# A change to a kernel

A Trainium2 kernel in raw Bass. Each change is traced through the code before it is run; then its result is given, and at the end why.

## The inputs

From the reference program:

~~~python
D_MODEL = 1024
BATCH = 1
SEQ = 256
DEPTH = 2
EPS = 1e-6
MLA_HEADS = 8
MLA_Q_LORA = 256
MLA_KV_LORA = 128
MLA_NOPE = 128
MLA_ROPE = 64
MLA_V = 128
MLA_QK = MLA_NOPE + MLA_ROPE
MLA_IN = MLA_Q_LORA + MLA_KV_LORA + MLA_ROPE
ROPE_THETA = 10000.0
Q_BLOCK = 128
MLSTM_HEADS = 8
MLSTM_V = D_MODEL // MLSTM_HEADS
MLSTM_QK = MLSTM_V // 2
MLSTM_QK_TOT = MLSTM_HEADS * MLSTM_QK
MLSTM_V_TOT = MLSTM_HEADS * MLSTM_V
MLSTM_IN = 2 * MLSTM_QK_TOT + MLSTM_V_TOT + D_MODEL + 2 * MLSTM_HEADS
MLSTM_CHUNK = 64
CONV_W = 4
GATE_CAP = 15.0
D_FF = 7 * D_MODEL // 2
N_EXPERTS = 8
TOP_K = 2
N_EVEN = (DEPTH + 1) // 2
N_ODD = DEPTH // 2
GRID_W = 64
HEAD_DIM = 64
ATT_Q_HEADS = 8
ATT_KV_HEADS = 2
ATT_Q_W = ATT_Q_HEADS * HEAD_DIM
ATT_KV_W = ATT_KV_HEADS * HEAD_DIM
HY_WIDTH = 512
HY_ORDER = 2
HY_BANDS = 16
HY_EMB = 1 + 2 * HY_BANDS
HY_FFN = 64
HY_FAST_DECAY = 0.3
HY_SLOW_DECAY = 1.5
HY_TARGET = 1e-2
GLA_HEADS = 4
GLA_DK = 64
GLA_DV = 128
GLA_RANK = 16
GLA_NORMALIZER = 16.0
def setup_inputs(seed=0):
    out = dict(first_inputs(seed))
    for name, value in second_inputs(seed + 1).items():
        if name != "x":
            out[name + "_2"] = value
    return out
def setup_inputs(seed=0):
    import zlib
    import numpy as np
    out = dict(_drawn_inputs(seed))
    spreads = {}
    factors = {'ln_mix_2': 2.943,
     'attn_qnorm_2': 8.0,
     'attn_knorm_2': 8.0,
     'hy_b1_2': 4.5,
     'hy_b2_2': 3.09,
     'hy_b3_2': 2.774,
     'hy_freq_2': 7.449,
     'gla_b_lr_2': 2.712,
     'gla_onorm_2': 6.929,
     'ln_x_2': 8.0,
     'ln_mem_2': 8.0,
     'x_qnorm_2': 8.0,
     'x_knorm_2': 8.0,
     'ln_mlp_2': 3.54}
    for name, (base, spread) in spreads.items():
        noise = np.random.default_rng([zlib.crc32(name.encode()), seed]).standard_normal(out[name].shape)
        drawn = base * np.exp(spread * noise) if base else spread * noise
        out[name] = jnp.asarray(drawn.astype(out[name].dtype))
    for name, factor in factors.items():
        out[name] = (out[name] * factor).astype(out[name].dtype)
    return out
~~~

## The kernel

This version passes the check below. Parts that the changes do not touch are left out, as marked.

~~~python
import math
from contextlib import ExitStack, contextmanager
import numpy as np
import concourse.bass as bass
from concourse import mybir
F32 = mybir.dt.float32
BF16 = mybir.dt.bfloat16
F32R = mybir.dt.float32r
I32 = mybir.dt.int32
U32 = mybir.dt.uint32
ALU = mybir.AluOpType
ACT = mybir.ActivationFunctionType
AX = mybir.AxisListType
P = 128
T = 256
TT = T // P
D = 1024
KD = D // P
EPS = 1e-6
# ... lines 20 to 22 left out
CAP = P
NE = 8
NJOB = NE + 4
UNIT = 256
NEG = -1e30
def constants():
    c = {}
    eye = np.eye(P, dtype=np.float32)
# ... lines 31 to 42 left out
    c["rot16"] = rotation(16)
    for g in range(2):
        e = np.zeros((P, P), np.float32)
        e[64 * g + i % 64, i] = 1.0
# ... lines 47 to 53 stand in the diff
    sel = np.zeros((NJOB, NJOB, P), np.float32)
    sel[np.arange(NJOB), np.arange(NJOB), :] = 1.0
    c["row_select"] = sel.reshape(NJOB, -1)
    c["earlier"] = (i[:, None] < i[None, :]).astype(np.float32)
# ... lines 58 to 75 left out
    cs = np.stack([np.cos(a), np.sin(a)])
# ... lines 77 to 83 left out
        self.kt, self.cols = ap.shape[1], ap.shape[2]
        self.loads = loads or [(lambda t: t, ap)]
class Stream:
# ... lines 87 to 108 left out
    def weights(self, w, cols, parts=1):
        for c in range(0, w.shape[1], cols):
            self.add(Slab(w[:, c:min(c + cols, w.shape[1])].rearrange("(k p) n -> p k n", p=P), parts))
def program(nc, A, out):
# ... lines 113 to 119 left out
        def vector(self, f):
            f(nc.vector)
# ... lines 122 to 126 left out
    def stage(*names):
# ... lines 128 to 137 left out
    def sb(c, name, shape, dt=F32):
        return c.enter_context(nc.sbuf_tensor(f"{name}_{nc.next_id()}", shape, dt))
    class Steps:
        def __init__(self, engine, sem):
            self.engine, self.sem, self.n = engine, sem, 0
        def did(self, inst):
            self.n += 1
            inst.then_inc(self.sem, 1)
            return self.n
        def settle(self, n=None):
            self.engine.wait_ge(self.sem, self.n if n is None else n)
    with ctx:
        ctx.enter_context(nc.allow_non_contiguous_dma(reason="small vectors"))
        ps = ctx.enter_context(nc.psum_tensor("ps", [P, 8, 512], F32))
# ... lines 152 to 157 left out
        w_hi = sb(ctx, "w_hi", [P, NHI, 2048], F32R)
        xh = sb(ctx, "x_hi", [P, KD, T], F32R)
        xl = sb(ctx, "x_lo", [P, KD, T], F32R)
# ... lines 161 to 167 stand in the diff
        zeros = sb(ctx, "zeros", [P, 512], BF16)
        junk = sb(ctx, "junk", [P, 8])
        eye = K["eye"]
        landed = [nc.alloc_semaphore(name=f"slab_landed{s}", num=100 + s) for s in range(NSLOT)]
        w_hi_done, w_lo_done, w_used, x_in, eye_in, early_in, rows_in, late_in, memory_in, spectra_in, spectra_out, cleared, routed_in = (
# ... lines 173 to 175 left out
        def bank(b):
            return ps[:, b, :]
        def flat(x):
            return x.rearrange("p a n -> p (a n)")
        def wide(x, n):
            return x.unsqueeze(1).broadcast_to([P, n, x.shape[1]])
        stream = Stream()
        cursor = {"next": 0, "hi": 0, "lo": 0}
        def rows(w):
# ... lines 185 to 198 left out
        for s in range(2):
# ... lines 200 to 204 left out
                return lambda t: t[:, k, 512:768].rearrange("p (h n) -> p h n", h=4)
            stream.add(Slab(w, 3, loads=[(nope_part(k), heads[:, k, :, 0:128]) for k in range(2)] + [(rope_part(k), heads[:, k, :, 128:192]) for k in range(2)]))
# ... lines 207 to 213 stand in the diff
        spectra_dram = [[nc.dram_tensor(f"spectra_{l}_{o}", (P, 2048), F32).ap() for o in range(2)] for l in range(2)]
        stream.start_section()
# ... lines 216 to 284 left out
        def linear(srcs, items, extra=(), pool=None, hooks={}, side_banks=0):
# ... lines 286 to 292 left out
            NB = 8 - side_banks - (1 if normed and side_banks == 0 else 0)
# ... lines 294 to 435 left out
            def f(engine, b, more):
                src = b[:, 0:dst.shape[1] * dst.shape[2]].rearrange("p (a n) -> p a n", a=dst.shape[1])
                return nc.vector.tensor_copy(dst, src)
            return f
        def scale_to(dst, rs):
            def f(engine, b, more):
                m = dst.shape[1]
                return nc.vector.tensor_tensor(dst, b[:, 0:m * T].rearrange("p (a n) -> p a n", a=m), wide(rs[:, :], m), ALU.mult)
            return f
        def scale_rows_to(dst, rcol):
            def f(engine, b, more):
                w = dst.shape[2]
                return nc.vector.tensor_tensor(dst, b[:, 0:TT * w].rearrange("p (t n) -> p t n", t=TT), rcol[:, :].unsqueeze(2).broadcast_to([P, TT, w]), ALU.mult)
            return f
        def add_to(dst):
            def f(engine, b, more):
                return nc.vector.tensor_tensor(dst, dst, b.rearrange("p (a n) -> p a n", a=dst.shape[1]), ALU.add)
            return f
        def fm(cols, out_, engine="dve"):
            return ("fm", cols, None, engine, out_)
        def tm(lo, width, out_, engine="dve"):
# ... lines 457 to 462 stand in the diff
            with ExitStack() as c, stage("squared", "summed", "shifted", "rooted", "inverted", "scaled") as \
                    (block, squared, summed, shifted, rooted, inverted, scaled):
                sq = squares or [sb(c, "squares", [P, part[0].shape[1], T]) for part in parts]
# ... lines 466 to 473 left out
                def _(act):
                    for i, (src, groups, mat, width, gain, dst) in enumerate(parts):
                        act.activation(sq[i][:, :, :], src, ACT.Square).then_inc(squared, 1)
# ... lines 477 to 505 left out
        def transposes(items, needs=None):
# ... lines 507 to 522 left out
                def _(act):
                    for g in range(0, len(items), 2):
                        act.wait_ge(turned, g + 1)
                        dst, b = outs(g)
                        act.activation(dst, b, ACT.Copy).then_inc(act_out, 1)
# ... lines 528 to 537 left out
                def _(pe):
                    for k in range(n):
                        pe.matmul(bank(k)[:, 0:T], rot[:, :], src[:, k, :], start=True, stop=True).then_inc(swapped, 1)
# ... lines 541 to 554 left out
                def _(pe):
                    for i, (m, src, dst) in enumerate(pairs):
                        pe.matmul(bank(i)[:, 0:T], m, src, start=True, stop=True).then_inc(made, 1)
                @block.vector
                def _(dve):
                    for i, (m, src, dst) in enumerate(pairs):
                        dve.wait_ge(made, i + 1)
                        dve.tensor_copy(dst, bank(i)[:, 0:T]).then_inc(outed, 1)
        def attention(heads, scale, causal, qs=None):
# ... lines 564 to 621 left out
                                op = dve.tensor_tensor(s[:, q, q * P:(q + 1) * P], s[:, q, q * P:(q + 1) * P], K["causal_add"][:, :], ALU.add)
# ... lines 623 to 698 left out
                rs = sb(c, "root", [P, T])
# ... lines 700 to 798 left out
        def experts(gate, up, down, routed, after):
            RJ, RB, CB, htm_hi, htm_lo, jobs, row_number, col_number = routed
            W, G, NS, R, KH = 512, 7, 7, 6, 4
# ... lines 802 to 874 left out
                        def weights(i, kt):
                            pe.wait_ge(lo_done, SLABS * j + i + 1)
                            return (x.rearrange("p (k n) -> p k n", k=kt) for x in (his[i % R], low[i % NS]))
# ... lines 878 to 1031 left out
                    def _(pe):
                        for t in range(4):
                            pe.matmul(bank(t)[:, 0:T], wlr[:, t // 2, t % 2 * P:(t % 2 + 1) * P], lr[:, :], start=True, stop=True).then_inc(made, 1)
# ... lines 1035 to 1174 left out
                            dve.tensor_tensor(am[:, j % 3, :], bank(j % 3)[:, 0:2 * P], K["gla_keep"][:, :], ALU.mult).then_inc(masked, 1)
                    @block.scalar
                    def _(act):
                        for j, (h, tt) in enumerate(U):
                            act.wait_ge(summed, j + 1)
                            act.activation(o[:, h, tt * P:(tt + 1) * P], bank(3 + j % 3)[:, 0:P], ACT.Copy).then_inc(outed, 1)
# ... lines 1181 to 1183 left out
                    def _(dve):
                        dve.tensor_tensor(flat(og[:, :, :]), flat(og[:, :, :]), flat(o[:, :, :]), ALU.mult).then_inc(gated, 1)
# ... lines 1186 to 1197 left out
                        def _(pool):
                            pool.memset(h2[64:65, :, :], 1.0).then_inc(one, 1)
# ... lines 1200 to 1230 left out
                sc = sb(c, "scale", [P, 512])
# ... lines 1232 to 1366 left out
                def _(act):
                    for o in range(2):
                        act.wait_ge(turned, o + 1)
                        act.activation(u[:, 0, :], turn_bank(o, 0), ACT.Copy).then_inc(act_out, 1)
# ... lines 1371 to 1406 left out
        def layer(l):
# ... lines 1408 to 1410 left out
            with ExitStack() as c:
                oa, oh_, og = (sb(c, n, [P, 4, T]) for n in ("o_attn", "o_hyena", "o_gla"))
                rs, rcol = sb(c, "root", [P, T]), sb(c, "root_column", [P, TT])
                x = Source(res[:, :, :], gain=gain_of("ln_mix", 8 * l), width=D, rs=rs, rcol=rcol)
                with ExitStack() as c1:
                    hc = sb(c1, "hy_convolved", [P, 12, T])
                    with ExitStack() as c2:
                        hy = sb(c2, "hy", [P, 12, T + 2])
                        def pad(pool):
                            pool.memset(hy[:, :, 0:1], 0.0).then_inc(cleared, 1)
# ... lines 1421 to 1427 stand in the diff
                                        act.activation(hc[:, k, :], hy[:, k, 0:T], ACT.Copy, scale=hconv(0, k)).then_inc(more["first_tap"], 1)
# ... lines 1429 to 1435 stand in the diff
                                        for k in (2 * j, 2 * j + 1):
                                            if t == 1:
                                                dve.wait_ge(more["first_tap"], k + 1)
                                            else:
                                                dve.wait_ge(more["second_tap"], k + 1)
                                            dve.scalar_tensor_tensor(out=hc[:, k, :], in0=hy[:, k, t:t + T], scalar=hconv(t, k), in1=hc[:, k, :],
                                                                     op0=ALU.mult, op1=ALU.add).then_inc(more["second_tap" if t == 1 else "convolved"], 1)
                            return f
                        hooks = {}
# ... lines 1445 to 1451 left out
                with ExitStack() as c1:
# ... lines 1453 to 1455 left out
                    with ExitStack() as c2:
                        aq, av = sb(c2, "aq", [P, 5, T]), sb(c2, "av", [P, TT, P])
                        def open_gate(k):
                            def f(act, more):
                                act.activation(og[:, 2 * k:2 * k + 2, :], og[:, 2 * k:2 * k + 2, :], ACT.Silu).then_inc(more["gate_open"], 1)
                            return f
                        items = pairs_of(0, [scale_to(aq[:, 0:2, :], rs), scale_to(aq[:, 2:4, :], rs)])
# ... lines 1463 to 1470 left out
                        with ExitStack() as c3:
                            turn_q, turn_k = sb(c3, "turn_q", [P, P]), sb(c3, "turn_k", [P, P])
                            cos_q, cos_k = sb(c3, "cos_q", [P, T]), sb(c3, "cos_k", [P, T])
                            sq = sb(c3, "squares", [P, 5, T])
# ... lines 1475 to 1479 left out
                                    dve.tensor_scalar(turn_[:, :], K["rot16"][:, :], vector(g, l), None, ALU.mult).then_inc(more["tables"], 1)
                                    dve.tensor_scalar(cos_[:, :], axial_cos, vector(g, l), None, ALU.mult).then_inc(more["tables"], 1)
                            def side_square(first, n, evicted):
                                def f(act, more):
                                    act.wait_ge(more["emptied"], evicted)
                                    act.activation(sq[:, first:first + n, :], aq[:, first:first + n, :], ACT.Square).then_inc(more["squared"], 1)
# ... lines 1486 to 1551 left out
                tmp = sb(c, "gated", [P, 2, 2, T])
# ... lines 1553 to 1580 left out
            with ExitStack() as c:
                q, k_, v = sb(c, "q", [P, 8, T]), sb(c, "k", [P, 8, T]), sb(c, "v", [P, TT, D])
                qs = sb(c, "q_scale", [P, TT, 4])
                rs, rs_m, rcol_m = sb(c, "root", [P, T]), sb(c, "root_memory", [P, T]), sb(c, "root_memory_column", [P, TT])
                with ExitStack() as c1:
# ... lines 1586 to 1632 left out
                    def side_shift_k(h):
                        def f(dve, more):
# ... lines 1635 to 1637 left out
                            dve.tensor_scalar(rk[:, h % 2, :], bank(7)[:, h % 2 * T:(h % 2 + 1) * T], 1.0 / 256, EPS, ALU.mult, ALU.add).then_inc(more["shifted_k"], 1)
                        return f
                    def side_root_k(h):
                        def f(act, more):
                            act.wait_ge(more["shifted_k"], h + 1)
                            act.activation(rk[:, h % 2, :], rk[:, h % 2, :], ACT.Sqrt).then_inc(more["rooted_k"], 1)
                        return f
                    def side_scale_k(h):
                        def f(dve, more):
                            dve.wait_ge(more["rooted_k"], h + 1)
                            dve.reciprocal(rk[:, h % 2, :], rk[:, h % 2, :]).then_inc(more["inverted_k"], 1)
                            dve.wait_ge(more["inverted_k"], h + 1)
                            dve.wait_ge(more["gained"], 1)
                            for k in range(2):
# ... lines 1652 to 1662 stand in the diff
                        hooks["pe", h + 3] = side_sum_q(h)
                    hooks["dve", 7] = side_scale_q
                    hooks["act", 6] = side_square(k_, 0, 4)
                    hooks["act", 7] = both(side_root_q, side_square(k_, 1, 5))
# ... lines 1667 to 1691 left out
        where = {}
# ... lines 1693 to 1718 left out
        vectors = sb(ctx, "vectors", [P, 3, P])
# ... lines 1720 to 1727 left out
        def vector(name, i, n=1, rows_=P):
            r = where[name] + i
            return vectors[0:rows_, which[name], r:r + n]
        def gain_of(name, first):
            return lambda k: vector(name, first + k)
        with ExitStack() as c:
            cos = sb(c, "cos", [P, T])
            sin = sb(c, "sin", [P, T])
            K["row_select"] = sb(c, "row_select", list(CONST["row_select"].shape))
            K["earlier"] = sb(c, "earlier", list(CONST["earlier"].shape))
            row_table = sb(c, "row_table", [P, 3, P])
# ... lines 1739 to 1767 left out
                    def _(pool):
                        pool.memset(row_table[:, :, :], 0.0).then_inc(cleared, 1)
                        pool.memset(ones[:, :], 1.0).then_inc(set_, 1)
                        pool.memset(zeros[:, :], 0.0).then_inc(set_, 1)
# ... lines 1772 to 1801 left out
                        st.did(dve.tensor_scalar(ang[:, 1, :], posf[:, :], K["inv_freq"][:, 0:1], None, ALU.mult)); st.settle()
# ... lines 1803 to 1807 left out
            with ExitStack() as c1:
                lat = sb(c1, "latents", [P, 4, T])
                rs = sb(c1, "root", [P, T])
# ... lines 1811 to 1817 left out
                rs_q, rs_kv, rcol = sb(c1, "root_q", [P, T]), sb(c1, "root_kv", [P, T]), sb(c1, "root_column", [P, TT])
# ... lines 1819 to 1823 left out
                items = []
# ... lines 1825 to 1833 left out
                for h in range(8):
                    lo = h % 2 * 64
# ... lines 1836 to 1839 left out
            mlp(Source(res[:, :, :], gain=gain_of("norm_ffn", 0)), True, 3584)
            with ExitStack() as c1:
                NH = 8
# ... lines 1843 to 1971 stand in the diff
                RB = sb(cm, "rank_rows", [P, NJOB, T])
                CB = sb(cm, "share_rows", [P, NJOB, T])
# ... lines 1974 to 1977 left out
                    hn = sb(c1, "normed", [P, KD, T])
                    htm = sb(c1, "by_token", [P, TT, D])
# ... lines 1980 to 1985 left out
                        def _(act):
                            act.activation(htm_hi[:, :, :], htm[:, :, :], ACT.Copy).then_inc(hi, 1)
                        @block.vector
                        def _(dve):
                            dve.wait_ge(hi, 1)
                            dve.tensor_tensor(flat(htm_lo[:, :, :]), flat(htm[:, :, :]), flat(htm_hi[:, :, :]).bitcast(F32), ALU.subtract).then_inc(lo, 1)
# ... lines 1992 to 1998 left out
                        def _(pool):
                            pool.iota(number[:, :], [[1, NE]], base=0, channel_multiplier=0, allow_small_or_imprecise_dtypes=True).then_inc(numbered, 1)
                            pool.iota(row_number[:, :], [[1, CAP]], base=0, channel_multiplier=0, allow_small_or_imprecise_dtypes=True).then_inc(numbered, 1)
                            pool.iota(col_number[:, :], [[0, 1]], base=0, channel_multiplier=1, allow_small_or_imprecise_dtypes=True).then_inc(numbered, 1)
# ... lines 2003 to 2061 left out
                        def _(act):
                            act.wait_ge(differed, 2)
                            act.activation(gg[:, :, 1:2], gg[:, :, 0:1], ACT.Exp).then_inc(expd, 1)
# ... lines 2065 to 2075 left out
        with ExitStack() as c:
            w1s, w2s = sb(c, "hy_w1", [33, 2, 64]), sb(c, "hy_w2", [64, 2, 64])
            w3s = [sb(c, "hy_w3", [65, 2048]) for _ in range(2)]
            sp = nc.sync
            cm = ExitStack()
            m_tm = sb(cm, "m_tm", [P, TT, D])
            sp.dma_start(m_tm[:, :, :], A["mem_2"][0].rearrange("(t p) d -> p t d", p=P)).then_inc(memory_in, 16)
            loads = 0
            for name in ("hy_pos", "hy_window", "dft"):
                sp.dma_start(K[name][:, :], A["c_" + name]).then_inc(spectra_in, 16)
                loads += 1
            for l in range(2):
                for dst, src in ((w1s[:, l, :], A["hy_w1_2"][l]), (w2s[:, l, :], A["hy_w2_2"][l]), (w3s[l][0:64, :], A["hy_w3_2"][l]),
                                 (w3s[l][64:65, :], A["hy_b3_2"][l].rearrange("(a n) -> a n", a=1))):
                    sp.dma_start(dst, src).then_inc(spectra_in, 16)
                    loads += 1
# ... lines 2092 to 2098 stand in the diff
                    loads += 1
            for i in range(BEFORE_MOE + AHEAD, len(stream.slabs)):
                fetch(sp, i)
            with stage("cleared_") as (block, cleared_):
                @block.gpsimd
                def _(pool):
                    pool.memset(wlr_all[:, :, :, :], 0.0).then_inc(cleared, 1)
# ... lines 2106 to 2117 left out
                def _(act):
                    act.dma_start(out[0].rearrange("(t p) d -> p t d", p=P), y[:, :, :]).then_inc(stored, 16)
                    act.wait_ge(stored, 16)
REDUCE_STEPS = 6
def reduce_angle(dve, st, ang, turns, out):
    magic = 1.5 * 2.0 ** 23
    two_pi = 2 * math.pi
    c1 = float(np.float32(6.28125))
    c2 = float(np.float32(two_pi - c1))
    c2 = float(np.float32(np.round(c2 * 2 ** 20) / 2 ** 20))
# ... lines 2128 to 2130 left out
    st.did(dve.scalar_tensor_tensor(out=out, in0=turns, scalar=-c1, in1=ang, op0=ALU.mult, op1=ALU.add)); st.settle()
    st.did(dve.scalar_tensor_tensor(out=out, in0=turns, scalar=-c2, in1=out, op0=ALU.mult, op1=ALU.add)); st.settle()
    st.did(dve.scalar_tensor_tensor(out=out, in0=turns, scalar=-c3, in1=out, op0=ALU.mult, op1=ALU.add)); st.settle()
# ... lines 2134 to 2138 left out
    arrays, A = {}, {}
# ... lines 2140 to 2142 left out
        A[name] = nc.dram_tensor(f"in_{name}_dram", a.shape, mybir.dt.from_np(a.dtype), kind="ExternalInput").ap()
# ... lines 2144 to 2147 left out
~~~

## The check

Each version is built for the chip and then run in the instruction-level simulator with its race detector on. The run must end, and the outputs must be finite and agree with the reference within bounds. A version can fail by a data race, a semaphore race, a deadlock, NaN or inf, wrong values, a read of memory that it has not written, or a refusal by the build. The simulator fills memory that was never written with NaN and refuses most reads of bytes that still belong to an earlier tile. The race detector takes semaphore waits and drains, with what follows from them, as order. Queue order serves between TensorE's matmuls and transposes, except in the row-tile case below; on another engine it does not order a compute instruction's write after an earlier compute instruction's read, whatever the distance. It also counts as data races, when nothing orders them, two engines on one PSUM bank and 32-partition quadrant, reads included; two matmuls from different row tiles of one tiling mode into one bank and quadrant; and two Pool instructions in which different Q7 cores both read or both write the same 16 partitions, the cores being counted from each operand's start partition. A wait on an engine's compute instruction covers its earlier compute instructions. Most reads of SBUF or PSUM bytes last written under another tensor's name are refused, padding included.

## Change 1, to the kernel above

~~~diff
--- before.py
+++ after.py
@@ -47,7 +47,7 @@
         c[f"twice{g}"] = e
     c["causal_add"] = np.where(i[None, :] <= i[:, None], 0.0, NEG).astype(np.float32)
     t = np.arange(T)
-    c["keep_st"] = (i[:, None] <= i[None, :]).astype(np.float32)
+    c["later"] = np.where(i[:, None] <= t[None, :], 0.0, -NEG).astype(np.float32)
     same = i[:, None] // 64 == i[None, :] // 64
     c["gla_keep"] = np.stack([same & (i[:, None] <= i[None, :]), same & (i[:, None] > i[None, :])], 1).astype(np.float32).reshape(P, -1)
     c["chunk_start"] = np.tile((t % 64 != 0).astype(np.float32)[None, :], (P, 1))
@@ -161,7 +161,7 @@
         x_hi, x_lo = xh, xl
         res = sb(ctx, "res", [P, KD, T])
         K = {}
-        ALWAYS = ("eye", "blocks64", "rot32", "rot16", "twice0", "twice1", "causal_add", "keep_st", "gla_keep", "inv_freq")
+        ALWAYS = ("eye", "blocks64", "rot32", "rot16", "twice0", "twice1", "causal_add", "later", "gla_keep", "inv_freq")
         for name in ALWAYS:
             K[name] = sb(ctx, name, list(CONST[name].shape))
         ones = sb(ctx, "ones", [P, P])
@@ -207,7 +207,8 @@
         stream.weights(A["mla_w_kvb"][0], 2048, 8)
         stream.weights(A["mla_w_out"][0], 256)
         mlp_weights(A["ffn_w_gate"][0], A["ffn_w_up"][0], A["ffn_w_down"][0], 3584)
-        stream.weights(A["mlstm_w_in"][0], 256)
+        for lo, hi in ((0, 1024), (3072, 3088), (1024, 3072)):
+            stream.weights(A["mlstm_w_in"][0][:, lo:hi], 256)
         stream.weights(A["mlstm_w_out"][0], 256)
         stream.weights(A["moe_router"][0], NE)
         BEFORE_MOE = len(stream.slabs)
@@ -457,6 +458,11 @@
             return ("tm", lambda w, k: w[:, k, lo:lo + width], width, engine, out_)
         def pairs_of(src, dsts):
             return [(src, [fm([0, P], f)]) for f in dsts]
+        def both(*fs):
+            def f(engine, more):
+                for g in fs:
+                    g(engine, more)
+            return f
         def residual():
             return pairs_of(0, [add_to(res[:, k:k + 2, :]) for k in range(0, KD, 2)])
         def rmsnorm(parts, squares=None, means=None):
@@ -1421,7 +1427,7 @@
                             pool.memset(hy[:, :, T + 1:T + 2], 0.0).then_inc(cleared, 1)
                         def first_tap(*slabs):
                             def f(act, more):
-                                act.wait_ge(cleared, 4 + 2 * l)
+                                act.wait_ge(cleared, 6 + 2 * l)
                                 for j in slabs:
                                     act.wait_ge(more["emptied"], j + 1)
                                     for k in (2 * j, 2 * j + 1):
@@ -1429,7 +1435,7 @@
                             return f
                         def other_taps(*slabs):
                             def f(dve, more):
-                                dve.wait_ge(cleared, 4 + 2 * l)
+                                dve.wait_ge(cleared, 6 + 2 * l)
                                 for j in slabs:
                                     dve.wait_ge(more["emptied"], j + 1)
                                     for t in (1, 2):
@@ -1652,11 +1658,6 @@
                                 dve.scalar_tensor_tensor(out=k_[:, 2 * h + k, :], in0=k_[:, 2 * h + k, :], scalar=gain[:, k:k + 1], in1=rk[:, h % 2, :],
                                                          op0=ALU.mult, op1=ALU.mult).then_inc(more["scaled_k"], 1)
                         return f
-                    def both(*fs):
-                        def f(engine, more):
-                            for g in fs:
-                                g(engine, more)
-                        return f
                     hooks = {("dve", 0): side_gain}
                     for h in range(4):
                         hooks["act", h + 2] = side_square(q, h, h)
@@ -1843,129 +1844,205 @@
                 og = sb(c1, "out_gate", [P, 8, T])
                 v = sb(c1, "v", [P, TT, D])
                 qk = sb(c1, "qk", [P, 8, T])
-                gi, gf = sb(c1, "gi", [8, T]), sb(c1, "gf", [8, T])
                 gtm = sb(c1, "gates_by_token", [P, TT, 16])
                 rs, rcol = sb(c1, "root", [P, T]), sb(c1, "root_column", [P, TT])
-                one8 = sb(c1, "one8", [8, T])
-                bb = sb(c1, "bias15", [8, 2])
-                B_neg, u, M, em = (sb(c1, n, [8, T]) for n in ("B_neg", "u", "M", "em"))
+                W3 = T + P
+                gt = sb(c1, "weights", [P, NH, W3])
+                emT = sb(c1, "floor_by_token", [P, NH, TT])
                 gate_b = vector("gate_b", 0, 2, 8)
                 conv_w = lambda j, k: vector("conv_w", 8 * j + k)
                 with ExitStack() as c2:
                     raw = sb(c2, "qk_raw", [P, 8, 3 + T])
-                    def pad(pool):
-                        pool.memset(raw[:, :, 0:3], 0.0)
+                    one8 = sb(c2, "one8", [8, T])
+                    bb = sb(c2, "bias15", [8, 2])
+                    B_neg, u, M, em = (sb(c2, n, [8, T]) for n in ("B_neg", "u", "M", "em"))
+                    uT = sb(c2, "u_by_token", [P, NH, TT])
+                    sel = K["row_select"][0:8, 0:8 * P].rearrange("p (h n) -> p h n", h=8)
+                    def prepare(pool):
+                        pool.memset(raw[:, :, 0:3], 0.0).then_inc(cleared, 1)
+                        pool.memset(one8[:, :], 1.0).then_inc(cleared, 1)
                     x = Source(res[:, :, :], gain=gain_of("norm_mix", 8), width=D, rs=rs, rcol=rcol)
                     items = pairs_of(0, [scale_to(raw[:, 2 * k:2 * k + 2, 3:3 + T], rs) for k in range(4)])
+                    items.append((0, [tm(0, 16, scale_rows_to(gtm[:, :, :], rcol))]))
                     items += [(0, [tm(0, 256, scale_rows_to(v[:, :, k * 256:(k + 1) * 256], rcol))]) for k in range(4)]
                     def open_gate(k):
                         def f(act, more):
                             act.activation(og[:, 2 * k:2 * k + 2, :], og[:, 2 * k:2 * k + 2, :], ACT.Sigmoid).then_inc(more["gate_open"], 1)
                         return f
                     items += [(0, [fm([0, P], scale_to(og[:, 2 * k:2 * k + 2, :], rs))], open_gate(k)) for k in range(4)]
-                    items.append((0, [tm(0, 16, scale_rows_to(gtm[:, :, :], rcol))]))
-                    linear([x], items, ("gate_open",), pad)
-                    transposes([([(gtm[:, t, 0:8], t * P) for t in range(TT)], gi[:, :]), ([(gtm[:, t, 8:16], t * P) for t in range(TT)], gf[:, :]),
-                                ([(row_table[:, 1, :], 0)], vectors[:, 1, :]), ([(row_table[:, 2, :], 0)], vectors[:, 2, :])], (late_in, 16 * n_late_loads))
-                    with stage("conv_step", "convolved", "smooth", "step", "bias_ready", "tanhed", "forget", "last_scan", "floor") as \
-                            (block, conv_step, convolved, smooth, step, bias_ready, tanhed, forget, last_scan, floor):
-                        @block.vector
-                        def _(dve):
-                            st = Steps(dve, step)
-                            dve.tensor_scalar(bb[:, :], gate_b, 1.0 / 15.0, None, ALU.mult).then_inc(bias_ready, 1)
-                            st.did(dve.memset(one8[:, :], 1.0))
-                            cs = Steps(dve, conv_step)
-                            for j in range(4):
-                                for k in range(8):
-                                    src, acc = raw[:, k, j:j + T], qk[:, k, :]
-                                    if j == 0:
-                                        cs.did(dve.tensor_scalar(acc, src, conv_w(0, k), None, ALU.mult))
+                    def first_tap(s):
+                        def f(act, more):
+                            act.wait_ge(cleared, 3)
+                            act.wait_ge(more["emptied"], s + 1)
+                            for k in (2 * s, 2 * s + 1):
+                                act.activation(qk[:, k, :], raw[:, k, 0:T], ACT.Copy, scale=conv_w(0, k)).then_inc(more["tapped"], 1)
+                        return f
+                    def other_taps(s):
+                        def f(dve, more):
+                            dve.wait_ge(cleared, 3)
+                            for j in (1, 2, 3):
+                                for k in (2 * s, 2 * s + 1):
+                                    if j == 1:
+                                        dve.wait_ge(more["tapped"], k + 1)
                                     else:
-                                        cs.settle(8 * (j - 1) + k + 1)
-                                        inst = dve.scalar_tensor_tensor(out=acc, in0=src, scalar=conv_w(j, k), in1=acc, op0=ALU.mult, op1=ALU.add)
-                                        if j == 3:
-                                            inst.then_inc(convolved, 1)
-                                        else:
-                                            cs.did(inst)
-                            dve.wait_ge(forget, 2)
-                            st.settle()
-                            st.did(dve.tensor_tensor_scan(B_neg[:, :], one8[:, :], gf[:, :], 0.0, ALU.mult, ALU.add)); st.settle()
-                            st.did(dve.scalar_tensor_tensor(out=u[:, :], in0=gi[:, :], scalar=15.0, in1=B_neg[:, :], op0=ALU.mult, op1=ALU.add)); st.settle()
-                            st.did(dve.tensor_tensor_scan(M[:, :], one8[:, :], u[:, :], 0.0, ALU.mult, ALU.max)); st.settle()
-                            dve.tensor_tensor(em[:, :], B_neg[:, :], M[:, :], ALU.subtract).then_inc(last_scan, 1)
-                        @block.scalar
-                        def _(act):
-                            act.wait_ge(bias_ready, 1)
-                            act.activation(gf[:, :], gf[:, :], ACT.Tanh, bias=bb[:, 1:2], scale=1.0 / 15.0).then_inc(tanhed, 1)
-                            act.activation(gi[:, :], gi[:, :], ACT.Tanh, bias=bb[:, 0:1], scale=1.0 / 15.0).then_inc(tanhed, 1)
-                            act.wait_ge(tanhed, 2)
-                            act.activation(gf[:, :], gf[:, :], ACT.Exp, scale=-15.0).then_inc(forget, 1)
-                            act.wait_ge(forget, 1)
-                            act.activation(gf[:, :], gf[:, :], ACT.Ln, bias=1.0).then_inc(forget, 1)
-                            act.wait_ge(last_scan, 1)
-                            act.activation(em[:, :], em[:, :], ACT.Exp).then_inc(floor, 1)
-                            for k in range(8):
-                                act.wait_ge(convolved, k + 1)
-                                act.activation(qk[:, k, :], qk[:, k, :], ACT.Silu, bias=vector("conv_b", k)).then_inc(smooth, 1)
+                                        dve.wait_ge(more["convolved"], 6 * s + 2 * (j - 2) + k % 2 + 1)
+                                    dve.scalar_tensor_tensor(out=qk[:, k, :], in0=raw[:, k, j:j + T], scalar=conv_w(j, k), in1=qk[:, k, :],
+                                                             op0=ALU.mult, op1=ALU.add).then_inc(more["convolved"], 1)
+                        return f
+                    def smooth(s):
+                        def f(act, more):
+                            for k in (2 * s, 2 * s + 1):
+                                act.wait_ge(more["convolved"], 6 * s + 4 + k % 2 + 1)
+                                act.activation(qk[:, k, :], qk[:, k, :], ACT.Silu, bias=vector("conv_b", k)).then_inc(more["smooth"], 1)
+                        return f
+                    def turn_gates(pe, more):
+                        pe.wait_ge(more["emptied"], 5)
+                        for i in range(2):
+                            for t in range(TT):
+                                mm = pe.transpose(bank(6)[0:8, i * T + t * P:i * T + (t + 1) * P], gtm[:, t, 8 * i:8 * i + 8], eye[:, :])
+                        pe.wait_ge(late_in, 16 * n_late_loads)
+                        for i in (1, 2):
+                            mm = pe.transpose(bank(5)[:, i * P:(i + 1) * P], row_table[:, i, :], eye[:, :])
+                        mm.then_inc(more["swapped"], 1)
+                    def bias(dve, more):
+                        dve.tensor_scalar(bb[:, :], gate_b, 1.0 / 15.0, None, ALU.mult).then_inc(more["bias_ready"], 1)
+                    def cap_gates(act, more):
+                        act.wait_ge(more["bias_ready"], 1)
+                        act.wait_ge(more["swapped"], 1)
+                        act.activation(M[:, :], bank(6)[0:8, T:2 * T], ACT.Tanh, bias=bb[:, 1:2], scale=1.0 / 15.0).then_inc(more["capped"], 1)
+                        act.activation(u[:, :], bank(6)[0:8, 0:T], ACT.Tanh, bias=bb[:, 0:1], scale=1.0 / 15.0).then_inc(more["capped"], 1)
+                        act.wait_ge(more["capped"], 1)
+                        act.activation(em[:, :], M[:, :], ACT.Exp, scale=-15.0).then_inc(more["forget"], 1)
+                        act.wait_ge(more["forget"], 1)
+                        act.activation(em[:, :], em[:, :], ACT.Ln, bias=1.0).then_inc(more["forget"], 1)
+                        act.activation(vectors[:, 1:3, :], bank(5)[:, P:3 * P].rearrange("p (a n) -> p a n", a=2), ACT.Copy).then_inc(more["capped"], 1)
+                    def scans(dve, more):
+                        st = Steps(dve, more["step"])
+                        dve.wait_ge(cleared, 3)
+                        dve.wait_ge(more["forget"], 2)
+                        dve.wait_ge(more["capped"], 2)
+                        st.did(dve.tensor_tensor_scan(B_neg[:, :], one8[:, :], em[:, :], 0.0, ALU.mult, ALU.add)); st.settle()
+                        st.did(dve.scalar_tensor_tensor(out=u[:, :], in0=u[:, :], scalar=15.0, in1=B_neg[:, :], op0=ALU.mult, op1=ALU.add)); st.settle()
+                        st.did(dve.tensor_tensor_scan(M[:, :], one8[:, :], u[:, :], 0.0, ALU.mult, ALU.max)); st.settle()
+                        st.did(dve.tensor_tensor(em[:, :], B_neg[:, :], M[:, :], ALU.subtract))
+                    def floors(act, more):
+                        act.wait_ge(more["step"], 4)
+                        act.activation(em[:, :], em[:, :], ACT.Exp).then_inc(more["floor"], 1)
+                    def spread_half(i):
+                        def f(pe, more):
+                            if i == 0:
+                                pe.wait_ge(more["floor"], 1)
+                                pe.wait_ge(more["capped"], 3)
+                                for n, row in enumerate((u, em)):
+                                    for t in range(TT):
+                                        pe.transpose(bank(7)[:, 16 * n + 8 * t:16 * n + 8 * t + 8], row[:, t * P:(t + 1) * P], eye[0:8, 0:8])
+                            else:
+                                pe.wait_ge(more["margin"], 8)
+                            for h in range(4 * i, 4 * i + 4):
+                                mm = pe.matmul(bank(5 + h % 4 // 2)[:, h % 2 * T:(h % 2 + 1) * T], sel[:, h, :], M[:, :], start=True, stop=True)
+                            mm.then_inc(more["spread"], 1)
+                        return f
+                    def margins(i):
+                        def f(dve, more):
+                            dve.wait_ge(more["spread"], i + 1)
+                            if i == 0:
+                                for n, col in enumerate((uT, emT)):
+                                    dve.tensor_copy(col[:, :, :].rearrange("p h t -> p t h"), bank(7)[:, 16 * n:16 * n + 16].rearrange("p (t h) -> p t h", t=TT)).then_inc(more["by_token"], 1)
+                                dve.wait_ge(more["by_token"], 2)
+                            for h in range(4 * i, 4 * i + 4):
+                                rows = bank(5 + h % 4 // 2)[:, h % 2 * T:(h % 2 + 1) * T]
+                                dve.scalar_tensor_tensor(out=gt[:, h, 0:T], in0=rows, scalar=uT[:, h, 0:1], in1=K["later"][:, :],
+                                                         op0=ALU.subtract, op1=ALU.max).then_inc(more["margin"], 1)
+                                dve.scalar_tensor_tensor(out=gt[:, h, T:W3], in0=rows[:, P:T], scalar=uT[:, h, 1:2], in1=K["later"][:, 0:P],
+                                                         op0=ALU.subtract, op1=ALU.max).then_inc(more["margin"], 1)
+                        return f
+                    def decays(i):
+                        def f(act, more):
+                            act.wait_ge(more["margin"], 8 * i + 8)
+                            act.activation(gt[:, 4 * i:4 * i + 4, :], gt[:, 4 * i:4 * i + 4, :], ACT.Exp, scale=-1.0).then_inc(more["decayed"], 1)
+                        return f
+                    hooks = {("dve", 0): bias, ("pe", 5): turn_gates, ("dve", 7): scans, ("act", 8): floors, ("pe", 8): spread_half(0), ("dve", 9): margins(0),
+                             ("act", 10): decays(0), ("pe", 10): spread_half(1), ("dve", 11): margins(1), ("act", 12): decays(1)}
+                    hooks["act", 2], hooks["act", 3] = first_tap(0), first_tap(1)
+                    hooks["act", 4], hooks["act", 5] = both(smooth(0), first_tap(2)), both(smooth(1), first_tap(3))
+                    hooks["act", 6], hooks["act", 7] = both(smooth(2), cap_gates), smooth(3)
+                    for s in range(4):
+                        hooks["dve", 3 + s] = other_taps(s)
+                    linear([x], items, ("gate_open", "tapped", "convolved", "smooth", "swapped", "bias_ready", "capped", "forget", "step", "floor", "spread", "by_token",
+                                        "margin", "decayed"), prepare, hooks=hooks, side_banks=3)
                 hh = sb(c1, "h", [P, 8, T])
                 with ExitStack() as c2:
-                    Mb, Eb, dn = (sb(c2, n, [P, 8, T]) for n in ("margin_rows", "floor_rows", "denominator"))
-                    uT = sb(c2, "u_col", [P, TT, 8])
-                    sel = K["row_select"][0:8, 0:8 * P].rearrange("p (h n) -> p h n", h=8)
-                    spread([(sel[:, h, :], M[:, :], Mb[:, h, :]) for h in range(8)])
-                    spread([(sel[:, h, :], em[:, :], Eb[:, h, :]) for h in range(8)])
-                    transposes([([(u[:, t * P:(t + 1) * P], 0)], uT[:, t, :]) for t in range(TT)])
-                    W3 = T + P
-                    gt = sb(c2, "weights", [P, 8, W3])
-                    keep = K["keep_st"][:, 0:P]
-                    with stage("margin", "decayed", "kept", "scored", "weighted", "summed", "absolute", "bounded", "inverted", "normed") as \
-                            (block, margin, decayed, kept, scored, weighted, summed, absolute, bounded, inverted, normed):
+                    hs = sb(c2, "h_by_token", [P, NH, TT, P])
+                    sq = sb(c2, "square", [P, P])
+                    sums, den, root = (sb(c2, n, [P, NH, TT]) for n in ("square_sums", "denominator", "root"))
+                    with stage("scored", "weighted", "summed", "squared", "step", "rooted", "scaled", "turned", "out") as \
+                            (block, scored, weighted, summed, squared, step, rooted, scaled, turned, outed):
+                        def mean(h):
+                            return bank(h // 2)[:, h % 2 * T:(h % 2 + 1) * T].rearrange("p (t n) -> p t n", t=TT)
                         @block.tensor
                         def _(pe):
-                            for h in range(NH):
+                            def score(h):
+                                if h >= 3:
+                                    pe.wait_ge(weighted, h - 2)
                                 lo = h % 2 * 64
                                 q_, k_ = qk[lo:lo + 64, h // 2, :], qk[lo:lo + 64, 4 + h // 2, :]
-                                pe.matmul(bank(h)[:, 0:T], k_[:, 0:P], q_, start=True, stop=True)
-                                pe.matmul(bank(h)[:, T:W3], k_[:, P:T], q_[:, P:T], start=True, stop=True).then_inc(scored, 1)
+                                pe.matmul(bank(5 + h % 3)[:, 0:T], k_[:, 0:P], q_, start=True, stop=True)
+                                pe.matmul(bank(5 + h % 3)[:, T:W3], k_[:, P:T], q_[:, P:T], start=True, stop=True).then_inc(scored, 1)
+                            def mix(h):
+                                pe.wait_ge(weighted, h + 1)
+                                blocks = [(0, gt[:, h, 0:P], 0, True, True), (1, gt[:, h, P:T], 0, True, False), (1, gt[:, h, T:W3], 1, False, True)]
+                                for t, w, kt, first, last in blocks:
+                                    pe.matmul(bank(4)[:, 2 * h + t:2 * h + t + 1], w, ones[:, 0:1], start=first, stop=last)
+                                for t, w, kt, first, last in blocks:
+                                    mm = pe.matmul(mean(h)[:, t, :], w, v[:, kt, h * P:(h + 1) * P], start=first, stop=last)
+                                mm.then_inc(summed, 1)
+                            for i in range(NH + 2):
+                                if i < NH:
+                                    score(i)
+                                if i >= 2:
+                                    mix(i - 2)
                             for h in range(NH):
-                                pe.wait_ge(weighted, h + 1)
-                                for dst, lhs in ((bank(h)[:, 0:T], lambda kt: v[:, kt, h * P:(h + 1) * P]), (bank(h)[:, T:2 * T], lambda kt: ones[:, :])):
-                                    pe.matmul(dst, lhs(0), gt[:, h, 0:T], start=True, stop=True)
-                                    mm = pe.matmul(dst[:, P:T], lhs(1), gt[:, h, T:W3], start=False, stop=True, skip_group_check=True)
-                                mm.then_inc(summed, 1)
+                                pe.wait_ge(scaled, h // 2 + 1)
+                                for t in range(TT):
+                                    mm = pe.transpose(bank(4 + h // 2)[:, h % 2 * T + t * P:h % 2 * T + (t + 1) * P], hs[:, h, t, :], eye[:, :])
+                                mm.then_inc(turned, 1)
                         @block.vector
                         def _(dve):
                             for h in range(NH):
-                                dve.tensor_scalar(gt[:, h, 0:T], Mb[:, h, :], uT[:, 0, h:h + 1], 0.0, ALU.subtract, ALU.max).then_inc(margin, 1)
-                                dve.tensor_scalar(gt[:, h, T:W3], Mb[:, h, P:T], uT[:, 1, h:h + 1], 0.0, ALU.subtract, ALU.max).then_inc(margin, 1)
+                                dve.wait_ge(scored, h + 1)
+                                dve.scalar_tensor_tensor(out=gt[:, h, :], in0=bank(5 + h % 3)[:, 0:W3], scalar=64 ** -0.5, in1=gt[:, h, :],
+                                                         op0=ALU.mult, op1=ALU.mult).then_inc(weighted, 1)
+                            st = Steps(dve, step)
+                            dve.wait_ge(summed, NH)
+                            st.did(dve.tensor_copy(flat(root[:, :, :]), bank(4)[:, 0:2 * NH])); st.settle()
+                            st.did(dve.scalar_tensor_tensor(out=flat(den[:, :, :]), in0=flat(root[:, :, :]), scalar=-1.0, in1=flat(root[:, :, :]),
+                                                            op0=ALU.mult, op1=ALU.max)); st.settle()
+                            st.did(dve.tensor_tensor(flat(den[:, :, :]), flat(den[:, :, :]), flat(emT[:, :, :]), ALU.max)); st.settle()
+                            st.did(dve.tensor_tensor(flat(den[:, :, :]), flat(den[:, :, :]), flat(den[:, :, :]), ALU.mult)); st.settle()
+                            st.did(dve.tensor_scalar(flat(den[:, :, :]), flat(den[:, :, :]), EPS, None, ALU.mult)); st.settle()
+                            dve.wait_ge(squared, NH * TT)
+                            st.did(dve.scalar_tensor_tensor(out=flat(root[:, :, :]), in0=flat(sums[:, :, :]), scalar=1.0 / P, in1=flat(den[:, :, :]),
+                                                            op0=ALU.mult, op1=ALU.add)); st.settle()
+                            dve.wait_ge(rooted, 1)
+                            st.did(dve.reciprocal(flat(root[:, :, :]), flat(root[:, :, :]))); st.settle()
+                            for n in range(NH // 2):
+                                r = root[:, 2 * n:2 * n + 2, :].rearrange("p h t -> p (h t)")
+                                dve.tensor_tensor(hs[:, 2 * n:2 * n + 2].rearrange("p h t n -> p (h t) n"), bank(n).rearrange("p (a n) -> p a n", a=4),
+                                                  r.unsqueeze(2).broadcast_to([P, 4, P]), ALU.mult).then_inc(scaled, 1)
                             for h in range(NH):
-                                dve.wait_ge(decayed, h + 1)
-                                dve.tensor_tensor(gt[:, h, 0:P], gt[:, h, 0:P], keep, ALU.mult).then_inc(kept, 1)
-                                dve.tensor_tensor(gt[:, h, T:W3], gt[:, h, T:W3], keep, ALU.mult).then_inc(kept, 1)
-                                dve.wait_ge(scored, h + 1)
-                                dve.wait_ge(kept, 2 * h + 2)
-                                dve.scalar_tensor_tensor(out=gt[:, h, :], in0=bank(h)[:, 0:W3], scalar=64 ** -0.5, in1=gt[:, h, :],
-                                                         op0=ALU.mult, op1=ALU.mult).then_inc(weighted, 1)
-                            for h in range(NH):
-                                dve.wait_ge(absolute, h + 1)
-                                dve.tensor_tensor(dn[:, h, :], dn[:, h, :], Eb[:, h, :], ALU.max).then_inc(bounded, 1)
-                                dve.wait_ge(bounded, h + 1)
-                                dve.reciprocal(dn[:, h, :], dn[:, h, :]).then_inc(inverted, 1)
-                                dve.wait_ge(inverted, h + 1)
-                                dve.tensor_tensor(hh[:, h, :], bank(h)[:, 0:T], dn[:, h, :], ALU.mult).then_inc(normed, 1)
+                                dve.wait_ge(turned, h + 1)
+                                dve.scalar_tensor_tensor(out=hh[:, h, :], in0=bank(4 + h // 2)[:, h % 2 * T:(h % 2 + 1) * T], scalar=vector("head_norm", h),
+                                                         in1=og[:, h, :], op0=ALU.mult, op1=ALU.mult).then_inc(outed, 1)
                         @block.scalar
                         def _(act):
                             for h in range(NH):
-                                act.wait_ge(margin, 2 * h + 2)
-                                act.activation(gt[:, h, :], gt[:, h, :], ACT.Exp, scale=-1.0).then_inc(decayed, 1)
-                            for h in range(NH):
                                 act.wait_ge(summed, h + 1)
-                                act.activation(dn[:, h, :], bank(h)[:, T:2 * T], ACT.Abs).then_inc(absolute, 1)
-                rmsnorm([(hh[:, :, :], [[k] for k in range(8)], ones, 128, gain_of("head_norm", 0), hh)])
-                with stage("gated") as (block, gated):
-                    @block.vector
-                    def _(dve):
-                        dve.tensor_tensor(flat(hh[:, :, :]), flat(hh[:, :, :]), flat(og[:, :, :]), ALU.mult).then_inc(gated, 1)
+                                for t in range(TT):
+                                    if h + t:
+                                        act.wait_ge(squared, TT * h + t)
+                                    act.activation(sq[:, :], mean(h)[:, t, :], ACT.Square, accum_out=sums[:, h, t:t + 1]).then_inc(squared, 1)
+                            act.wait_ge(step, 6)
+                            act.activation(flat(root[:, :, :]), flat(root[:, :, :]), ACT.Sqrt).then_inc(rooted, 1)
                 linear([Source(hh[:, :, :])], residual())
             with ExitStack() as cm:
                 RJ = sb(cm, "rank_by_pass", [P, TT, NJOB])
@@ -2092,7 +2169,7 @@
             for name in ("axial_cos", "axial_sin", "chunk_start", "idft"):
                 sp.dma_start(K[name][:, :], A["c_" + name]).then_inc(spectra_in, 16)
                 loads += 1
-            sp.wait_ge(cleared, 2)
+            sp.wait_ge(cleared, 4)
             for l in range(2):
                 for d in range(2):
                     sp.dma_start(wlr_all[16 * d:16 * d + 16, l, d, :], A["gla_w_lr_2"][l, d]).then_inc(spectra_in, 16)
~~~

### Trace

1. The hunks in order.
 - `keep_st` [128,128] becomes `later` [128,256], holding 0 or 1e30. `ALWAYS` follows.
 - The `mlstm_w_in` slabs are reordered: columns 0:1024, 3072:3088, 1024:3072.
 - `both` moves outward.
 - The waits on `cleared` in the taps go from 4+2l to 6+2l, and `sp` waits for 4 in place of 2.
 - In mLSTM, the conv, gates, scans, spreads and decays become hooks of `linear` on side banks 5 to 7. `gt` and `emT` live in `c1`.
 - The mLSTM core becomes token-major: scores in banks 5 to 7, denominators in bank 4, means in banks 0 to 3, `hs` transposed back into banks 4 to 7. `rmsnorm` and the gate block are folded in.

2. Slab order. 1024/256 = 4 slabs, then one of 16 columns, then 2048/256 = 8, so 13 in all. The old split of 3088 also gave 13. The items are 4 qk pairs, the gate item (index 4), 4 of `v` and 4 of `og`. Each item meets its slab.

3. Does `cleared` still count right? The `row_table` memset makes it 1, and `prepare` adds two: 3, the value that `first_tap`, `other_taps` and `scans` await. The `wlr_all` memset makes 4, which `sp` awaits. The two pads of layer 0 make 6, those of layer 1 make 8, against `6 + 2 * l`. All match.

4. Conv counts. For slab s, j=1 brings `convolved` to 6s+1 and 6s+2. j=2 awaits `6 * s + 0 + k % 2 + 1`, that is 6s+1 and 6s+2. j=3 awaits 6s+3 and 6s+4, and `smooth` awaits 6s+5 and 6s+6. For s=3, k=7 the last is 24, the total of 4 slabs times 6. j=1 awaits `tapped` k+1, and ScalarE awaited `emptied` s+1 before it, so VectorE's reads of `raw` are ordered after its own eviction.

5. Are the vectors read before they are written? `conv_w` is now read at hook 2, while `vectors[:, 1:3, :]` is filled in `cap_gates`. Which table holds `conv_w` stands in left-out lines (1693-1718), so no verdict rests on it.

6. Do the hooks wait in a circle? `turn_gates` needs `emptied` 5. `cap_gates` (act 6) needs `swapped`, `scans` (dve 7) needs `forget` 2, `floors` (act 8) needs `step` 4, `spread_half(0)` (pe 8) needs `floor`, and `margins(0)` (dve 9) needs `spread` 1. Then `decays(0)` is act 10, `spread_half(1)` (pe 10) needs `margin` 8, `margins(1)` is dve 11 and `decays(1)` is act 12. Every wait points to a hook of equal or lower index on another engine, with none back. The loop of `linear` is left out; the printed waits show no cycle.

7. Side banks. `NB = 8 - 3 = 5`, so items use five banks. Banks 5 and 6 are read by ScalarE before `capped` 3, which `spread_half(0)` awaits. The second half writes banks 5 and 6 after `margin` 8, when VectorE's reads are finished. Of the hooks, only the two `by_token` copies read bank 7, and VectorE awaits their count before its margins. These are ordered.

8. Mask values. For kept pairs the result is max(M-u, 0), as before. For the others it is 1e30, and Exp with scale -1 gives 0. Columns T:W3 use `later[:, 0:P]`, right for keys 128 to 255 against tokens 128 to 255. The instruction has one PSUM and one SBUF tensor input, which is legal on VectorE.

9. Score matmuls. `score(3)` writes bank 5 from row tile 64 while `score(0)` used row tile 0. It awaits `weighted` 1, which VectorE gives after `scored` 1. Ordered. Bank 4 sums: each t=1 group starts, then accumulates with no other start in bank 4 between. The `has_written` rule of the Trainium skill's PSUM page is kept, in the mean banks too.

10. Means against squares. `mean(h)` is `bank(h // 2)[:, h % 2 * T:...]`, so heads 0 and 1 share bank 0, on all 128 partitions. ScalarE for h=0 does `act.wait_ge(summed, h + 1)`, that is 1, then reads `mean(0)` twice from bank 0. TensorE's next `mix(1)` has the single wait `pe.wait_ge(weighted, h + 1)`, that is 2, and writes bank 0 columns 256:512.

11. Does anything order `mix(1)` after those two reads? TensorE's waits in its first loop are all on `weighted`. VectorE raises `weighted` after `scored` alone, with no wait on `squared` before `dve.wait_ge(squared, NH * TT)`, which comes after all eight weightings. So nothing holds `mix(1)` behind `squared` 2, and of TensorE's counts the squares wait only for `summed` 1. The same holds for heads 2 and 3 in bank 1, and up to 6 and 7 in bank 3. The columns are disjoint, but the Trainium skill's PSUM page makes the unit the bank and quadrant: a TensorE write with a ScalarE read there is a collision. The suspicion stands.

12. The transposes back. `turned` is raised per head, and the wait is `pe.wait_ge(scaled, h // 2 + 1)`, that is 1 for both h=0 and h=1. VectorE awaits `turned` 1 and reads bank 4 columns 0:256, while the transposes of head 1 write bank 4 columns 256:512 with no wait on `outed`. This is a second pair of the same kind, later in the block.

13. The rest of the block. `sq` is rewritten only after `squared` counts, as `if h + t` gives 1, 2, up to 15. The `den` and `root` chain settles at each step, and `step` 6 is the combined mean, before Sqrt. `root` is first a copy of the sums and is overwritten after a settle. Bank 4 is read by VectorE before `scaled` 1, so its reuse is ordered. The values look right: the mean square over the square of the denominator, plus EPS, is folded as mean square plus EPS times den squared. The space total cannot be formed, since `linear`'s buffers are left out; the old core's three [P,8,T] buffers are gone.

14. Weighing. The counts, the mask and the hook order hold. The first fault met is ScalarE's square of `mean(0)` in bank 0 against `mix(1)`, unordered by any wait. The transposes in banks 4 to 7 come second. Values would probably be right in the simulator, so the race detector should report it. The forecast is a PSUM bank race.

Verdict before the run: it fails with a data race (chance of passing: 4 in 100).

### Result

The version failed with a data race.

~~~text
PsumBankConflict: PSUM bank conflict (core 0): Activation READ(ps) and the earlier PE WRITE(ps) both use PSUM bank 0, partitions 0-31, and nothing orders them: the earlier instruction is PE instruction #3216 and engine Activation is only synchronized with PE instructions through #3208.
Prior Instruction I-5087 :  PE Matmult out=[dt.float32@ps_set+384:[[4096, 128], [1, 128]]] in=[dt.float32@v_4043_set+1152:[[2048, 128], [1, 128]], dt.float32@weights_4048_set+640:[[3072, 128], [1, 128]]] start_tensor_calc=False stop_tensor_calc=True tile_size=(128, 128) tile_position=(0, 0)  update:S[summed_5058]++1
Current Instruction I-5220 : ACT Activation wait:S[summed_5058]>=1 out=[dt.float32@square_5052_set:[[128, 128], [1, 128]], dt.float32@square_sums_5053_set:[[16, 128], [1, 1]]] in=[dt.float32@ps_set:[[4096, 128], [1, 128]], 0, 1, 0] func=ActivationFunctionType.Square  update:S[squared_5059]++1
~~~

## Trying a fix

Steps 10 and 11 found this fault. PE #3216, the `summed` matmul of `mix(1)`, writes bank 0 from column 384; the Activation, the first square, holds order only through #3208, from `summed` 1. Step 12's `turned` pair needs the same cure: the reader waits for both heads of its bank.

~~~diff
--- before.py
+++ after.py
@@ -2031,5 +2031,5 @@
                                                   r.unsqueeze(2).broadcast_to([P, 4, P]), ALU.mult).then_inc(scaled, 1)
                             for h in range(NH):
-                                dve.wait_ge(turned, h + 1)
+                                dve.wait_ge(turned, h // 2 * 2 + 2)
                                 dve.scalar_tensor_tensor(out=hh[:, h, :], in0=bank(4 + h // 2)[:, h % 2 * T:(h % 2 + 1) * T], scalar=vector("head_norm", h),
                                                          in1=og[:, h, :], op0=ALU.mult, op1=ALU.mult).then_inc(outed, 1)
@@ -2037,5 +2037,5 @@
                         def _(act):
                             for h in range(NH):
-                                act.wait_ge(summed, h + 1)
+                                act.wait_ge(summed, h // 2 * 2 + 2)
                                 for t in range(TT):
                                     if h + t:
~~~

Both waits become 2, 2, 4, 4, 6, 6, 8, 8, so each bank gets its last write before its first read. TensorE waits on neither `squared` nor `outed`, so no circle arises, and the largest count is the 8 increments given. No buffer is added. The remaining risk is a fault that the race hid: a value in the folded norm, or the later `cleared` counts; both recount correctly. Chance of passing: 88 in 100.

The patched version passed the check.

The run confirms that both waits together pass the check; neither hunk ran alone, and the patched version was not run on a chip. The patch cures the fault. "Its first read" is false of banks 4 to 7, which VectorE read earlier. TensorE does await `squared` indirectly, through `scaled`, but after all eight `summed` increments, so no circle arises.

## Why change 1 failed

The deciding rule, from the check and the PSUM page of the Trainium skill, goes by bank and 32-partition quadrant, reads included; disjoint columns do not help. Before the change each head had its own `bank(h)`, so a per-head `summed` covered the bank's last write. A chip would be harmed where the accesses overlap: the skill measures `PSUM_COLLISION` with wrong data read (this kernel on a chip: not run).

The trace in hindsight. The forecast was right. Steps 10 and 11 decided it. Step 12's second pair is real by the code; the failing run stopped earlier, and the patched version removes it.

Step 6 is false in "Every wait points to a hook of equal or lower index on another engine": `act.wait_ge(more["forget"], 1)` and `dve.wait_ge(more["by_token"], 2)` await their own engine's earlier instructions. Its finding of no cycle stands. Step 13 is false in "as `if h + t` gives 1, 2, up to 15": those counts come from `TT * h + t`, and `if h + t` only skips the wait before the first square.

Step 5, and step 6 for the loop of `linear`, rested on left-out lines. The patched version's pass settles both doubts, as well as the space total of step 13 and its guess that the values are right, for the simulator.

To carry over. When a change packs several results into one PSUM bank, check that any two accesses by different engines to the same bank and 32-partition quadrant are ordered, reads included. Either access may wait for the other: here the reader waits for the other head's writes, but those writes could also have waited for the reader.
